# A change to a kernel

A Trainium2 kernel in raw Bass. Each change is traced through the code before it is run; then its result is given, and at the end why.

## The inputs

From the reference program:

~~~python
D_MODEL = 1024
BATCH = 1
SEQ = 512
DEPTH = 1
GLA_HEADS = 4
GLA_DK = 64
GLA_DV = 128
GLA_LOWRANK = 16
GLA_GATE_NORM = 16.0
GLA_CHUNK = 64
SWA_HEADS = 8
SWA_KV_HEADS = 2
SWA_HD = 64
WINDOW = 128
ROPE_THETA = 500000.0
ROPE_DIMS = SWA_HD // 4
N_GROUPS = 4
EXPERTS_PER_GROUP = 8
TOP_K_IN_GROUP = 2
D_EXPERT = 256
EPS = 1e-6
GLA_WIDTH = GLA_HEADS * GLA_DV
SWA_WIDTH = SWA_HEADS * SWA_HD
MIX_WIDTH = GLA_WIDTH + SWA_WIDTH
IN_SIZES = (GLA_HEADS * GLA_DK,
            GLA_HEADS * GLA_DK,
            GLA_WIDTH,
            GLA_WIDTH,
            GLA_LOWRANK,
            SWA_WIDTH,
            SWA_KV_HEADS * SWA_HD,
            SWA_KV_HEADS * SWA_HD)
IN_WIDTH = sum(IN_SIZES)
kernel_name = "hymba_gla_swa_sink_hier_moe_adaln"
_drawn_inputs = setup_inputs
def setup_inputs(seed: int = 0) -> dict:
    key = jax.random.key(seed)
    ks = jax.random.split(key, 24)
    D, L = D_MODEL, DEPTH
    nrm = lambda k, shape, s: jax.random.normal(k, shape, jnp.float32) * s
    return {
        "x": nrm(ks[0], (BATCH, SEQ, D), 1.0),
        "c": nrm(ks[1], (BATCH, D), 1.0),
        "positions": (jnp.arange(SEQ, dtype=jnp.int32)[None, :]
                      + jax.random.randint(ks[2], (BATCH, 1), 0, 1024, dtype=jnp.int32)),
        "ada_w": nrm(ks[3], (L, D, 6 * D), D ** -0.5),
        "ada_b": nrm(ks[4], (L, 6 * D), 0.02),
        "norm_mix_g": 1.0 + nrm(ks[5], (L, D), 0.02),
        "w_in": nrm(ks[6], (L, D, IN_WIDTH), D ** -0.5),
        "gla_w_a2": nrm(ks[7], (L, GLA_LOWRANK, GLA_HEADS * GLA_DK), GLA_LOWRANK ** -0.5),
        "gla_b_a2": nrm(ks[8], (L, GLA_HEADS * GLA_DK), 0.02),
        "gla_norm_g": 1.0 + nrm(ks[9], (L, GLA_HEADS, GLA_DV), 0.02),
        "swa_sinks": nrm(ks[10], (L, SWA_HEADS), 0.5),
        "w_out": nrm(ks[11], (L, MIX_WIDTH, D), MIX_WIDTH ** -0.5),
        "norm_ffn_g": 1.0 + nrm(ks[12], (L, D), 0.02),
        "w_grp": nrm(ks[13], (L, D, N_GROUPS), D ** -0.5),
        "b_grp": nrm(ks[14], (L, N_GROUPS), 0.01),
        "w_exp": nrm(ks[15], (L, D, N_GROUPS * EXPERTS_PER_GROUP), D ** -0.5),
        "b_exp": nrm(ks[16], (L, N_GROUPS * EXPERTS_PER_GROUP), 0.01),
        "w_gate": nrm(ks[17], (L, N_GROUPS, EXPERTS_PER_GROUP, D, D_EXPERT), D ** -0.5),
        "w_up": nrm(ks[18], (L, N_GROUPS, EXPERTS_PER_GROUP, D, D_EXPERT), D ** -0.5),
        "w_down": nrm(ks[19], (L, N_GROUPS, EXPERTS_PER_GROUP, D_EXPERT, D), D_EXPERT ** -0.5),
        "final_norm_g": 1.0 + nrm(ks[20], (D,), 0.02),
    }
def setup_inputs(seed=0):
    import zlib
    import numpy as np
    out = dict(_drawn_inputs(seed))
    spreads = {}
    factors = {'gla_b_a2': 5.789,
     'gla_norm_g': 7.24,
     'swa_sinks': 17.935,
     'b_grp': 20.055,
     'b_exp': 20.404,
     'final_norm_g': 9.08,
     'norm_ffn_g': 4.301}
    for name, (base, spread) in spreads.items():
        noise = np.random.default_rng([zlib.crc32(name.encode()), seed]).standard_normal(out[name].shape)
        drawn = base * np.exp(spread * noise) if base else spread * noise
        out[name] = __import__('jax').numpy.asarray(drawn.astype(out[name].dtype))
    for name, factor in factors.items():
        out[name] = (out[name] * factor).astype(out[name].dtype)
    return out
~~~

## The kernel

This version passes the check below. Parts that the changes do not touch are left out, as marked.

~~~python
from contextlib import ExitStack
import numpy as np
import concourse.bass as bass
from concourse import mybir
P = 128
SEQ, D = 512, 1024
NB = SEQ // P
KD = D // P
GH, DK, DV, RANK = 4, 64, 128, 16
CHUNK = 64
SH, SKV, HD = 8, 2, 64
ROPE = HD // 4
# ... lines 13 to 15 left out
NE = NG * EPG
F = 256
FC = F // P
# ... lines 19 to 26 left out
NCH = len(CHUNKS)
PARTS = [1, 0, 2, 4, 3, 5]
# ... lines 29 to 41 stand in the diff
AX = mybir.AxisListType.X
def _projected(n, first, second, mods=()):
    last = n + 1 == NB
    return ([first, ("gla_decay", n), ("probs_turn", n), second, *mods, ("gla_operands", n)] +
# ... lines 46 to 62 left out
     ("norm2", 3), ("router", 2), ("places", 1), ("h_turn", 3), ("router", 3), ("places", 2), ("places", 3)]
)
# ... lines 65 to 71 stand in the diff
                 final_norm_g, out):
    h_rows = nc.dram_tensor("h_rows", [2 * SEQ, D], F32, kind="Internal").ap()
    y_rows = nc.dram_tensor("y_rows", [2 * SEQ, D], F32, kind="Internal").ap()
    table = nc.dram_tensor("pair_table", [ROWS * NE, 1], I32, kind="Internal").ap()
    with ExitStack() as ctx:
        def sb(name, shape, dt=F32):
            return ctx.enter_context(nc.sbuf_tensor(name, shape, dt))
        def sem(name):
            return ctx.enter_context(nc.semaphore(name))
# ... lines 81 to 124 left out
        gt_f = sb("gt_f", [P, D])
        gla_g = sb("gla_g", [P, GH * DV])
        sqT = sb("sqT", [P, 4, P])
        skT = sb("skT", [P, SKV, NB, P])
# ... lines 129 to 134 stand in the diff
        r16 = sb("r16", [P, P])
        ind16 = sb("ind16", [P, 2])
        blockm = sb("blockm", [P, P])
        band = sb("band", [P, 2 * P])
        ones = sb("ones", [P, P])
# ... lines 140 to 152 left out
        ps = [ctx.enter_context(nc.psum_tensor(f"ps{i}", [P, 512], F32)) for i in range(8)]
# ... lines 154 to 171 left out
        turn_ready, turn_free, ang_ready, trig_ready = (
            sem(n) for n in ('turn_ready', 'turn_free', 'ang_ready', 'trig_ready'))
# ... lines 174 to 200 left out
            sem(n) for n in ('h_turned', 'h_col'))
        logits_ready, logits_read, pairs_marked, places_ready = (
# ... lines 203 to 232 stand in the diff
            sem(n) for n in ('y_in3', 'y1_added', 'y2_added', 'y_squared'))
        y_mean, y_rstd, ynorm, out_done = (
# ... lines 235 to 240 left out
        gate_v = w_gate.rearrange("l g e (p k) f -> (l g e) p (k f)", k=KD)
        up_v = w_up.rearrange("l g e (p k) f -> (l g e) p (k f)", k=KD)
        down_v = w_down.rearrange("l g e (k p) d -> (l g e) p k d", p=P)
        SLOT = 2 * KD * F + FC * D
        slot = [ring[:, i * SLOT:(i + 1) * SLOT] for i in range(3)] + [wide[:, 0:SLOT]]
        wg_sb = [t[:, 0:KD * F].rearrange("p (k f) -> p k f", k=KD) for t in slot]
        wu_sb = [t[:, KD * F:2 * KD * F].rearrange("p (k f) -> p k f", k=KD) for t in slot]
        wd_sb = [t[:, 2 * KD * F:SLOT].rearrange("p (k d) -> p k d", k=FC) for t in slot]
# ... lines 249 to 255 stand in the diff
        rt = hreg[:, 3 * D:4 * D]
        mixT = [ring[:, at_c[0] + i * D:at_c[0] + (i + 1) * D].rearrange("p (k t) -> p k t", k=KD) for i in range(2)]
        sq2t = ring[:, at_c[0] + 2 * D:at_c[0] + 3 * D]
# ... lines 259 to 264 left out
        eidx = sb("eidx", [P, NE])
        gkey = sb("gkey", [P, NG])
# ... lines 267 to 285 stand in the diff
        y_sb = [[ring[:, (2 * b + r) * D:(2 * b + r + 1) * D] for r in range(2)] for b in range(NB)]
        x_in = [x_in0, x_in1, x_in2, x_in3]
# ... lines 288 to 293 left out
        def bank_of(stage):
            return stage[2] if stage[0:2] == ("proj", 0) else TURN[stage] % 2
# ... lines 296 to 300 left out
        def _(sp):
# ... lines 302 to 341 left out
            def expert(e, u):
                gates(e, u)
                sp.dma_start(wd_sb[u], down_v[e]).then_inc(wd_sem[u], 16)
# ... lines 345 to 356 left out
            sp.wait_ge(out_proj_done, 2 * NB)
            sp.wait_ge(squares2, 2 * NB)
# ... lines 359 to 367 stand in the diff
                    e = SLOTS * j + u
                    sp.wait_ge(e_gate_up, SLOTS * (j - 1) + u + 1)
                    gates(e, u)
                    sp.wait_ge(e_down, SLOTS * (j - 1) + u + 1)
# ... lines 372 to 392 stand in the diff
            for b in range(NB):
                for r in range(2):
                    sp.dma_start(y_sb[b][r], y_rows[r * SEQ + b * P:r * SEQ + (b + 1) * P, :])\
                        .then_inc(y_in[r][b], 16)
            for b in range(NB):
                for i in range(2):
                    cols = slice(512 * i, 512 * (i + 1))
                    sp.wait_ge(ynorm, 2 * b + i + 1)
                    sp.dma_start(out_v[b][:, cols], xres[:, b, cols]).then_inc(out_done, 16)
            sp.wait_ge(out_done, 16 * 2 * NB)
        @block.gpsimd
        def _(pool):
            n_const = [0]
            def made(ins, wait=True):
                n_const[0] += 1
                ins.then_inc(consts, 1)
                if wait:
                    pool.wait_ge(consts, n_const[0])
# ... lines 411 to 428 left out
            made(pool.affine_select(out=ustrict[:, :], in_=ustrict[:, :], compare_op=ALU.is_ge, fill=0.0, base=-1,
                                    pattern=[[1, P]], channel_multiplier=-1))
# ... lines 431 to 434 left out
            made(pool.affine_select(out=band[:, 0:P], in_=band[:, 0:P], compare_op=ALU.is_ge, fill=-BIG, base=-1,
                                    pattern=[[1, P]], channel_multiplier=-1))
            made(pool.affine_select(out=band[:, P:2 * P], in_=band[:, P:2 * P], compare_op=ALU.is_ge, fill=-BIG,
                                    base=0, pattern=[[-1, P]], channel_multiplier=1))
            imp = dict(allow_small_or_imprecise_dtypes=True)
# ... lines 440 to 446 stand in the diff
                pool.wait_ge(ready, n)
                pool.tensor_tensor(rstd[:, o:o + i], ssq[:, o:o + i], halfm[:, 0:i], ALU.pow).then_inc(done, 1)
# ... lines 449 to 452 left out
            pool.dma_start(table.rearrange("(p a n) o -> p a (n o)", p=P, a=2),
                           padt.unsqueeze(1).broadcast_to([P, 2, ROWS * NE // P // 2])).then_inc(table_out, 16)
            for st in MIXER_ORDER:
# ... lines 456 to 459 left out
                elif st[0] == "places":
                    b = st[1]
                    pool.wait_ge(slot_ready, b + 1)
                    if b == 0:
                        pool.wait_ge(table_out, 16)
                    for i in (b, NB + b):
                        pool.indirect_dma_start(
                            out=table, out_offset=bass.IndirectOffsetOnAxis(ap=slot_i[:, i:i + 1], axis=0),
# ... lines 468 to 540 stand in the diff
        def _(act):
# ... lines 542 to 575 left out
            for st in MIXER_ORDER:
                kind = st[0]
                if kind in ("proj", "mod"):
                    r = TURN[st]
                    act.wait_ge(turn_ready, r + 1)
                    if kind == "proj":
# ... lines 582 to 584 left out
                        act.activation(proj[:, st[2], lo:hi], ps[bank_of(st)][:, 0:hi - lo], ACT.Copy)\
                            .then_inc(turn_free, 1)
                    else:
                        i = st[1]
                        part, cols = PARTS[i // 2], slice((i % 2) * PC, (i % 2 + 1) * PC)
# ... lines 590 to 596 stand in the diff
                elif kind == "decay_logit":
                    act.wait_ge(logit_ready, 1)
                    act.activation(loga[:, 0:2, :], ps[2][:, :].rearrange("p (b n) -> p b n", b=2), ACT.Copy)\
# ... lines 600 to 674 left out
                elif kind == "h_turn":
                    b = st[1]
                    for i in range(2):
                        act.wait_ge(h_turned, 2 * b + i + 1)
                        act.activation(hcT[:, 4 * i:4 * i + 4, :], ps[i][:, :].rearrange("p (k t) -> p k t", k=4),
                                       ACT.Copy).then_inc(h_col, 1)
# ... lines 681 to 686 left out
            act.wait_ge(router_step, 1)
# ... lines 688 to 722 stand in the diff
                for i in range(2):
                    cols = slice(512 * i, 512 * (i + 1))
                    act.wait_ge(y2_added, 2 * b + i + 1)
                    act.activation(y_sb[b][0][:, cols], xres[:, b, cols], ACT.Square, scale=D ** -0.5,
                                   accum_out=ssq[:, 8 + 4 * i + b:9 + 4 * i + b]).then_inc(y_squared, 1)
        @block.vector
        def _(dve):
            links = [0]
            def link(ins):
                links[0] += 1
                ins.then_inc(chain, 1)
                dve.wait_ge(chain, links[0])
# ... lines 735 to 816 left out
            for st in MIXER_ORDER:
# ... lines 818 to 989 left out
                elif kind == "gla_output":
# ... lines 991 to 993 left out
                    for h in range(GH):
                        dve.scalar_tensor_tensor(out=state[0:CHUNK, h, :], in0=state[CHUNK:P, h, :],
                                                 scalar=dec[CHUNK:P, 2 * h + 1:2 * h + 2], in1=kv[CHUNK:P, h, :],
                                                 op0=ALU.mult, op1=ALU.add).then_inc(gla_state, 1)
# ... lines 998 to 1002 left out
                    dve.tensor_tensor(proj[:, n, CV:CG].rearrange("p (h v) -> p h v", h=GH),
                                      ps[2][:, :].rearrange("p (h v) -> p h v", h=GH),
                                      rstd[:, 4:8].unsqueeze(2).broadcast_to([P, GH, DV]), ALU.mult)\
                                          .then_inc(gla_normed, 1)
            dve.tensor_tensor(eg, lg[:, :, 0:NG], gmax.unsqueeze(2).broadcast_to([P, NB, NG]), ALU.subtract)\
# ... lines 1008 to 1072 stand in the diff
                for i in range(2):
                    cols = slice(512 * i, 512 * (i + 1))
                    dve.scalar_tensor_tensor(out=y1[:, cols], in0=y1[:, cols], scalar=topw[:, 0, b:b + 1],
                                             in1=xres[:, b, cols], op0=ALU.mult, op1=ALU.add).then_inc(y1_added, 1)
                for i in range(2):
                    cols = slice(512 * i, 512 * (i + 1))
# ... lines 1079 to 1081 left out
                    dve.scalar_tensor_tensor(out=xres[:, b, cols], in0=y2[:, cols], scalar=topw[:, 1, b:b + 1],
                                             in1=y1[:, cols], op0=ALU.mult, op1=ALU.add).then_inc(y2_added, 1)
            def finish(b):
                dve.wait_ge(y_squared, 2 * b + 2)
                dve.scalar_tensor_tensor(out=ssq[:, 8 + b:9 + b], in0=ssq[:, 8 + b:9 + b], scalar=EPS,
                                         in1=ssq[:, 12 + b:13 + b], op0=ALU.add, op1=ALU.add).then_inc(y_mean, 1)
# ... lines 1088 to 1100 left out
        def _(pe):
# ... lines 1102 to 1141 left out
            for st in MIXER_ORDER:
# ... lines 1143 to 1313 left out
                elif kind == "places":
# ... lines 1315 to 1323 left out
                    pe.matmul(here, ustrict[:, :], cnt[:, b, :], start=b == 0, stop=True).then_inc(places_ready, 1)
                    if b == NB - 1:
                        pe.wait_ge(slot_ready, b)
                        for a in range(NB):
                            mm = pe.matmul(ps[2][:, 0:NE], ones[:, :], cnt[:, a, :],
                                           start=a == 0, stop=a == NB - 1)
                        mm.then_inc(places_ready, 1)
            def turn_tile(src, done):
# ... lines 1332 to 1375 stand in the diff
            group(0, first=True)
# ... lines 1377 to 1396 stand in the diff
def kernel(**inputs):
# ... lines 1398 to 1409 left out
~~~

## The check

Each version is built for the chip and then run in the instruction-level simulator with its race detector on. The run must end, and the outputs must be finite and agree with the reference within bounds. A version can fail by a data race, a semaphore race, a deadlock, NaN or inf, wrong values, a read of memory that it has not written, or a refusal by the build. The simulator fills memory that was never written with NaN and refuses most reads of bytes that still belong to an earlier tile.

## Change 1, to the kernel above

~~~diff
--- before.py
+++ after.py
@@ -29,13 +29,14 @@
 PC = 512
 NPC = 2 * len(PARTS)
 KH = KD // 2
-CAP = 96
-EXTRA = -(-SEQ // CAP) - 1
-ROWS = (EXTRA + 1) * CAP
+TILE = 64
+DEEP = SEQ // TILE - 1
+ROWS = SEQ
+XT = 2 * SEQ // TILE - 1
 PAD = 8192
 BIG = 1.0e30
 SLOTS = 4
-AHEAD = 3
+NP = NE // 2
 F32, I32, U32 = mybir.dt.float32, mybir.dt.int32, mybir.dt.uint32
 ALU = mybir.AluOpType
 ACT = mybir.ActivationFunctionType
@@ -65,7 +66,7 @@
 FIRST = [0, 2, 1, 3] + list(range(4, NPC))
 X_BANK = [4, 5, 6, 3, 4, 5, 6, 4]
 SMALL = 16 * 9
-CONSTS = 38
+CONSTS = 39
 TURN = {s: n for n, s in enumerate(s for s in MIXER_ORDER if s[0] in ("proj", "mod"))}
 def layer_kernel(nc, x, c, positions, ada_w, ada_b, norm_mix_g, w_in, gla_w_a2, gla_b_a2, gla_norm_g,
                  swa_sinks, w_out, norm_ffn_g, w_grp, b_grp, w_exp, b_exp, w_gate, w_up, w_down,
@@ -129,6 +130,7 @@
         lowT = sb("lowT", [32, SEQ])
         wa2 = sb("wa2", [RANK + 1, GH * DK])
         fin_g = amp_f
+        gt_fh = gt_f[:, 0:D // 2]
         ident = sb("ident", [P, P])
         causal = sb("causal", [P, P])
         u16 = sb("u16", [P, P])
@@ -203,30 +205,27 @@
             sem(n) for n in ('logits_ready', 'logits_read', 'pairs_marked', 'places_ready'))
         slot_ready, router_step, router_exps, table_set = (
             sem(n) for n in ('slot_ready', 'router_step', 'router_exps', 'table_set'))
-        table_out, ids_out, tab_in = (
-            sem(n) for n in ('table_out', 'ids_out', 'tab_in'))
+        table_out, ids_out, tab_in, extra_ready = (
+            sem(n) for n in ('table_out', 'ids_out', 'tab_in', 'extra_ready'))
         w_in0, w_in1, w_in2, w_in3 = (
             sem(n) for n in ('w_in0', 'w_in1', 'w_in2', 'w_in3'))
         wd_in0, wd_in1, wd_in2, wd_in3 = (
             sem(n) for n in ('wd_in0', 'wd_in1', 'wd_in2', 'wd_in3'))
-        hg_init, idx_ready, pair_ready, dma_let = (
-            sem(n) for n in ('hg_init', 'idx_ready', 'pair_ready', 'dma_let'))
-        gath0, gath1, gath2, gath3 = (
-            sem(n) for n in ('gath0', 'gath1', 'gath2', 'gath3'))
+        hg_init, ids_ready, idx_ready, pair_ready = (
+            sem(n) for n in ('hg_init', 'ids_ready', 'idx_ready', 'pair_ready'))
+        dma_let, gath0, gath1 = (
+            sem(n) for n in ('dma_let', 'gath0', 'gath1'))
         scat0, scat1, scat2, scat3 = (
             sem(n) for n in ('scat0', 'scat1', 'scat2', 'scat3'))
         e_turned, e_tokens_dve, e_tokens_act, e_gate_up = (
             sem(n) for n in ('e_turned', 'e_tokens_dve', 'e_tokens_act', 'e_gate_up'))
-        e_silu, e_act, e_down, e_out = (
-            sem(n) for n in ('e_silu', 'e_act', 'e_down', 'e_out'))
-        ov_w, ov_idx, ov_gath = (
-            sem(n) for n in ('ov_w', 'ov_idx', 'ov_gath'))
-        ov_turned, ov_copied, ov_gate_up, ov_silu = (
-            sem(n) for n in ('ov_turned', 'ov_copied', 'ov_gate_up', 'ov_silu'))
-        ov_act, ov_down, ov_out, ov_scat = (
-            sem(n) for n in ('ov_act', 'ov_down', 'ov_out', 'ov_scat'))
-        ov_free, ov_done = (
-            sem(n) for n in ('ov_free', 'ov_done'))
+        e_silu, e_act, e_act_turned, e_act_copied = (
+            sem(n) for n in ('e_silu', 'e_act', 'e_act_turned', 'e_act_copied'))
+        e_down, e_out = (
+            sem(n) for n in ('e_down', 'e_out'))
+        ov_ids, ov_idx, ov_free, ov_done = (
+            sem(n) for n in ('ov_ids', 'ov_idx', 'ov_free', 'ov_done'))
+        pe_let = sem('pe_let')
         fg_in, y_in0, y_in1, y_in2 = (
             sem(n) for n in ('fg_in', 'y_in0', 'y_in1', 'y_in2'))
         y_in3, y1_added, y2_added, y_squared = (
@@ -249,7 +248,8 @@
         w_sem = [w_in0, w_in1, w_in2, w_in3]
         wd_sem = [wd_in0, wd_in1, wd_in2, wd_in3]
         h_stored = [h_st0, h_st1, h_st2, h_st3]
-        gath = [gath0, gath1, gath2, gath3]
+        gath = [gath0, gath1]
+        y_halves = y_rows.rearrange("r (a d) -> (r a) d", a=2)
         scat = [scat0, scat1, scat2, scat3]
         hb = hreg[:, 0:2 * D].rearrange("p (a d) -> p a d", a=2)
         hcT = hreg[:, 2 * D:3 * D].rearrange("p (k t) -> p k t", k=KD)
@@ -267,19 +267,30 @@
         ekey = sb("ekey", [P, NE])
         slot_i = sb("slot_i", [P, 2 * NB], I32)
         pair_i = sb("pair_i", [P, 2 * NB], I32)
-        steps = sb("steps", [P, EXTRA])
-        extra_i = sb("extra_i", [P, 1], I32)
-        ids = rt[0:CAP, 704:704 + NE].bitcast(I32)
-        now = rt[0:CAP, 800:808].bitcast(I32).rearrange("p (u a) -> p u a", u=4)
+        halves = sb("halves", [P, 1])
+        nths = rt[:, 924:924 + XT]
+        depths = rt[:, 940:940 + DEEP]
+        extra_i = rt[:, 948:949].bitcast(I32)
+        xtile_i = rt[:, 950:950 + 2 * XT].bitcast(I32).rearrange("p (a n) -> p a n", a=2)
+        ids = rt[:, 640:640 + NE].bitcast(I32)
+        scat_ids = rt[:, 672:672 + NE].bitcast(I32)
+        gath_ids = rt[:, 704:704 + NP].bitcast(I32)
+        now = rt[:, 720:726].bitcast(I32)
+        xids = rt[:, 726:728].bitcast(I32)
+        xrun = rt[:, 736:736 + 4 * NE].rearrange("p (a n) -> p a n", a=4)
+        xcol = rt[:, 864:864 + 4 * XT].rearrange("p (a n) -> p a n", a=4)
         EOFF = [0]
         def take(n):
             EOFF[0] += n
             return pflat[:, EOFF[0] - n:EOFF[0]]
-        hg = [take(D)[0:CAP, :] for i in range(4)]
-        heT = [take(KD * CAP).rearrange("p (k t) -> p k t", k=KD) for i in range(2)]
-        eo = [take(D)[0:CAP, :] for i in range(2)]
-        sg = [take(FC * CAP) for i in range(2)]
-        eact = [take(FC * CAP).rearrange("p (c t) -> p c t", c=FC) for i in range(2)]
+        hg = [take(D) for i in range(2)]
+        heT = [take(KD * P).rearrange("p (k t) -> p k t", k=KD) for i in range(2)]
+        eo = [take(D // 2) for i in range(SLOTS)]
+        sg = [take(F)[TILE:P, :] for i in range(2)]
+        eact = [take(F)[0:TILE, :] for i in range(2)]
+        eactT = [take(FC * TILE).rearrange("p (c t) -> p c t", c=FC) for i in range(2)]
+        xmask = take(XT * NE).rearrange("p (t n) -> p t n", t=XT)
+        xdeep = take(DEEP * NE).rearrange("p (n m) -> p n m", n=NE)
         assert EOFF[0] <= NB * WIN
         padt = shared(1, 2048, ROWS * NE // P // 2).bitcast(I32)
         mo_t = shared(0, 3 * D, D)
@@ -359,9 +370,10 @@
             sp.wait_ge(x1_done, 2 * NB)
             expert(2, 2)
             sp.wait_ge(ids_out, 16 * 2 * NB)
-            sp.dma_start(ids, table[0:CAP * NE, :].rearrange("(q e) o -> q (e o)", e=NE))\
-                .then_inc(tab_in, 16)
-            sp.wait_ge(gath[2], 16)
+            for a in range(2):
+                sp.dma_start(ids[a * TILE:(a + 1) * TILE, :],
+                             table[0:TILE * NE, :].rearrange("(q e) o -> q (e o)", e=NE)).then_inc(tab_in, 16)
+            sp.wait_ge(gath[1], 16)
             expert(3, 3)
             def refill(j):
                 for u in range(SLOTS):
@@ -372,21 +384,25 @@
                     sp.dma_start(wd_sb[u], down_v[e]).then_inc(wd_sem[u], 16)
             with sp.Fori(1, NE // SLOTS) as j:
                 refill(j)
-            sp.wait_ge(router_step, 3)
-            extra = sp.value_load(extra_i[0:1, 0:1], min_val=0, max_val=EXTRA)
+            sp.wait_ge(extra_ready, 1)
+            extra = sp.value_load(extra_i[0:1, 0:1], min_val=0, max_val=XT)
             with sp.If(extra > 0):
-                sp.wait_ge(e_down, NE)
+                sp.wait_ge(e_down, NE - SLOTS + 1)
+                sp.sem_inc(ov_free, 1)
                 with sp.Fori(0, extra) as m:
-                    with sp.Fori(0, NE) as e:
-                        sp.wait_ge(ov_free, m * NE + e + 1)
-                        sp.dma_start(slot[0][:, 0:KD * F], gate_v[e]).then_inc(ov_w, 16)
-                        sp.dma_start(slot[0][:, KD * F:2 * KD * F], up_v[e]).then_inc(ov_w, 16)
-                        sp.dma_start(wd_sb[0], down_v[e]).then_inc(ov_w, 16)
-                        with nc.allow_non_contiguous_dma("one id a place"):
-                            sp.dma_start(now[:, 0, 1:2], table[bass.ds((m + 1) * CAP * NE, CAP * NE), :]
+                    e = sp.value_load(xtile_i[0:1, 0, bass.ds(m, 1)], min_val=0, max_val=NE - 1)
+                    at = sp.value_load(xtile_i[0:1, 1, bass.ds(m, 1)], min_val=0, max_val=DEEP * TILE * NE)
+                    sp.wait_ge(ov_free, m + 1)
+                    sp.dma_start(slot[0][:, 0:KD * F], gate_v[e]).then_inc(w_sem[0], 16)
+                    sp.dma_start(slot[0][:, KD * F:2 * KD * F], up_v[e]).then_inc(w_sem[0], 16)
+                    sp.dma_start(wd_sb[0], down_v[e]).then_inc(wd_sem[0], 16)
+                    with nc.allow_non_contiguous_dma("one id a place"):
+                        for a in range(2):
+                            sp.dma_start(xids[a * TILE:(a + 1) * TILE, 0:1],
+                                         table[bass.ds(at, TILE * NE), :]
                                          .rearrange("(q e) o -> q (e o)", e=NE)[:, bass.ds(e, 1)])\
-                                             .then_inc(ov_idx, 16)
-                sp.wait_ge(ov_free, extra * NE + 1)
+                                .then_inc(ov_ids, 16)
+                sp.wait_ge(ov_free, extra + 1)
                 sp.sem_inc(ov_done, 1)
             for i in range(4):
                 sp.wait_ge(scat[i], 16 * (NE // 4))
@@ -440,7 +456,8 @@
             made(pool.iota(eidx[:, :], pattern=[[1, NE]], base=0, channel_multiplier=0, **imp))
             made(pool.iota(ekey[:, :], pattern=[[-1, NE]], base=NE, channel_multiplier=0, **imp))
             made(pool.iota(gkey[:, :], pattern=[[-1, NG]], base=NG, channel_multiplier=0, **imp))
-            made(pool.iota(steps[:, :], pattern=[[CAP, EXTRA]], base=CAP, channel_multiplier=0, **imp))
+            made(pool.memset(halves[:, :], 1.0))
+            made(pool.memset(halves[0:TILE, :], 0.0))
             made(pool.iota(pair_i[:, :], pattern=[[P, 2 * NB]], base=0, channel_multiplier=1))
             assert n_const[0] == CONSTS, n_const[0]
             def power(o, i, ready, n, done):
@@ -468,73 +485,79 @@
                             in_=pair_i[:, i:i + 1], in_offset=None).then_inc(ids_out, 16)
                 elif st == ("out_proj", 3, 0):
                     pool.wait_ge(mix_copied, 2 * NB)
-                    for i in range(4):
+                    for i in range(2):
                         pool.memset(hg[i], 0.0).then_inc(hg_init, 1)
+                    pool.iota(depths, pattern=[[TILE, DEEP]], base=TILE, channel_multiplier=0, **imp)\
+                        .then_inc(hg_init, 1)
+                    pool.iota(nths, pattern=[[1, XT]], base=0, channel_multiplier=0, **imp).then_inc(hg_init, 1)
             for b in range(NB):
                 pool.wait_ge(h_stored[b], 2 * 16)
             pool.wait_ge(hg_init, 4)
-            pool.wait_ge(tab_in, 16)
-            last_pair = pool.to_reg(2 * SEQ - 1)
+            pool.wait_ge(tab_in, 2 * 16)
+            pairs = ids.rearrange("p (n a) -> p a n", a=2)
+            for a in range(2):
+                pool.tensor_copy(gath_ids[a * TILE:(a + 1) * TILE, :], pairs[a * TILE:(a + 1) * TILE, a, :])\
+                    .then_inc(ids_ready, 1)
+            pool.tensor_scalar(scat_ids, ids, 2.0, halves[:, 0:1], ALU.mult, ALU.add).then_inc(ids_ready, 1)
+            pool.wait_ge(ids_ready, 3)
+            last_row = pool.to_reg(2 * SEQ - 1)
+            last_half = pool.to_reg(4 * SEQ - 1)
             def hold():
                 pool.sem_inc(dma_let, 1)
-            def pick(e, u):
-                pool.tensor_copy(now[:, u, 0:1], ids[:, bass.ds(e, 1)]).then_inc(idx_ready, 1)
-            def gather(from_ids, u):
-                pool.indirect_dma_start(out=hg[u], out_offset=None, in_=h_rows,
+            def gather(rows, from_ids, into, done):
+                pool.indirect_dma_start(out=into, out_offset=None, in_=h_rows,
                                         in_offset=bass.IndirectOffsetOnAxis(ap=from_ids, axis=0),
-                                        bounds_check=last_pair, oob_is_err=False).then_inc(gath[u], 16)
-            def scatter(e, u, src, done):
-                pool.indirect_dma_start(out=y_rows, out_offset=bass.IndirectOffsetOnAxis(ap=now[:, u, 1:2], axis=0),
-                                        in_=src, in_offset=None, bounds_check=last_pair, oob_is_err=False)\
+                                        bounds_check=last_row, oob_is_err=False).then_inc(done, 16)
+            def scatter(at, src, done):
+                pool.indirect_dma_start(out=y_halves, out_offset=bass.IndirectOffsetOnAxis(ap=at, axis=0),
+                                        in_=src, in_offset=None, bounds_check=last_half, oob_is_err=False)\
                     .then_inc(done, 16)
-            for e in range(AHEAD):
-                gather(ids[:, e:e + 1], e)
-            def step(e, u, j, first=False, last=False):
+            for i in range(2):
+                gather(P, gath_ids[:, i:i + 1], hg[i], gath[i])
+            def pair_ahead(n, i):
+                there = n if isinstance(n, int) else pool.snap(n + 0)
+                pool.wait_ge(e_turned, n - 1)
+                pool.tensor_copy(now[:, 4 + i:5 + i], gath_ids[:, bass.ds(there, 1)]).then_inc(idx_ready, 1)
+                pool.wait_ge(idx_ready, n - 1)
+                hold()
+                gather(P, now[:, 4 + i:5 + i], hg[i], gath[i])
+            def give(e, u, j, first):
                 here = e if isinstance(e, int) else pool.snap(e + 0)
-                if not (last and u >= 1):
-                    ahead = e + AHEAD if isinstance(e, int) else pool.snap(e + AHEAD)
-                    into = (u + AHEAD) % 4
-                    if not (first and u == 0):
-                        pool.wait_ge(e_turned, e)
-                        hold()
-                    pick(ahead, into)
-                    pool.wait_ge(idx_ready, e + 1)
-                    hold()
-                    gather(now[:, into, 0:1], into)
                 if not first:
                     pool.wait_ge(scat[u], 16 * j)
                     hold()
-                pool.tensor_copy(now[:, u, 1:2], ids[:, bass.ds(here, 1)]).then_inc(pair_ready, 1)
+                pool.tensor_copy(now[:, u:u + 1], scat_ids[:, bass.ds(here, 1)]).then_inc(pair_ready, 1)
                 pool.wait_ge(pair_ready, e + 1)
-                pool.wait_ge(e_out, 2 * (e + 1))
+                pool.wait_ge(e_out, e + 1)
                 hold()
-                scatter(e, u, eo[u % 2], scat[u])
-            for u in range(SLOTS):
-                step(u, u, 0, first=True)
+                scatter(now[:, u:u + 1], eo[u], scat[u])
+            def group(j, first=False, last=False):
+                for u in range(SLOTS):
+                    if u % 2 == 0 and not last:
+                        pair_ahead(2 * j + 2 + u // 2, u // 2)
+                    give(SLOTS * j + u, u, j, first)
+            group(0, first=True)
             with pool.Fori(1, NE // SLOTS - 1) as j:
-                for u in range(SLOTS):
-                    step(SLOTS * j + u, u, j)
-            for u in range(SLOTS):
-                step(NE - SLOTS + u, u, NE // SLOTS - 1, last=True)
-            pool.wait_ge(router_step, 3)
-            extra = pool.value_load(extra_i[0:1, 0:1], min_val=0, max_val=EXTRA)
+                group(j)
+            group(NE // SLOTS - 1, last=True)
+            pool.wait_ge(extra_ready, 1)
+            extra = pool.value_load(extra_i[0:1, 0:1], min_val=0, max_val=XT)
             with pool.If(extra > 0):
                 for i in range(4):
                     pool.wait_ge(scat[i], 16 * (NE // 4))
-                pool.sem_inc(ov_free, 1)
                 with pool.Fori(0, extra) as m:
-                    with pool.Fori(0, NE) as e:
-                        n = m * NE + e
-                        pool.wait_ge(ov_idx, (n + 1) * 16)
-                        hold()
-                        pool.indirect_dma_start(out=hg[0], out_offset=None, in_=h_rows,
-                                                in_offset=bass.IndirectOffsetOnAxis(ap=now[:, 0, 1:2], axis=0),
-                                                bounds_check=last_pair, oob_is_err=False).then_inc(ov_gath, 16)
-                        pool.wait_ge(ov_out, (n + 1) * 2)
-                        hold()
-                        scatter(e, 0, eo[0], ov_scat)
-                        pool.wait_ge(ov_scat, (n + 1) * 16)
-                        pool.sem_inc(ov_free, 1)
+                    pool.wait_ge(ov_ids, (m + 1) * 32)
+                    hold()
+                    pool.tensor_scalar(xids[:, 1:2], xids[:, 0:1], 2.0, halves[:, 0:1], ALU.mult, ALU.add)\
+                        .then_inc(ov_idx, 1)
+                    pool.wait_ge(ov_idx, m + 1)
+                    hold()
+                    gather(TILE, xids[0:TILE, 0:1], hg[0][0:TILE, :], gath[0])
+                    pool.wait_ge(e_out, m + NE + 1)
+                    hold()
+                    scatter(xids[:, 1:2], eo[0], scat[0])
+                    pool.wait_ge(scat[0], (m + NE // SLOTS + 1) * 16)
+                    pool.sem_inc(ov_free, 1)
             for b in range(NB):
                 power(8 + b, 1, y_mean, b + 1, y_rstd)
         @block.scalar
@@ -590,7 +613,11 @@
                         dst = {2: gt_a, 4: gt_f, 3: sh_f, 5: gt_f}[part]
                         if part == 5:
                             act.wait_ge(amp_ready, 1)
-                        act.activation(dst[:, cols], ps[bank_of(st)][:, :], ACT.Copy).then_inc(turn_free, 1)
+                        if part == 5:
+                            rows = slice((i % 2) * TILE, (i % 2 + 1) * TILE)
+                            act.activation(gt_fh[rows, :], ps[bank_of(st)][rows, :], ACT.Copy).then_inc(turn_free, 1)
+                        else:
+                            act.activation(dst[:, cols], ps[bank_of(st)][:, :], ACT.Copy).then_inc(turn_free, 1)
                 elif kind == "low_turn":
                     act.wait_ge(low_turned, 1)
                     act.activation(lowT[0:RANK, :], ps[7][0:RANK, :], ACT.Copy).then_inc(low_ready, 1)
@@ -688,35 +715,41 @@
             act.activation(rt[:, 0:16], rt[:, 0:16], ACT.Exp).then_inc(router_exps, 1)
             act.wait_ge(router_step, 2)
             act.activation(rt[:, 32:36], rt[:, 32:36], ACT.Exp).then_inc(router_exps, 1)
-            def turn(e, u):
-                act.wait_ge(e_turned, e + 1)
-                act.activation(heT[u % 2][:, 4:8, :], ps[1][:, 0:4 * CAP].rearrange("p (k t) -> p k t", k=4),
-                               ACT.Copy).then_inc(e_tokens_act, 1)
+            def turn(n, i):
+                act.wait_ge(e_turned, n + 1)
+                act.activation(heT[i][:, 4:8, :], ps[1][:, :].rearrange("p (k t) -> p k t", k=4), ACT.Copy)\
+                    .then_inc(e_tokens_act, 1)
             def silu(e, u):
                 act.wait_ge(e_gate_up, e + 1)
-                act.activation(sg[u % 2], ps[2 + u % 2][:, 0:FC * CAP], ACT.Silu).then_inc(e_silu, 1)
-            def group(j, first=False, last=False):
+                act.activation(sg[u % 2], ps[2 + u % 2][0:TILE, 0:F], ACT.Silu).then_inc(e_silu, 1)
+            def hidden(e, u):
+                act.wait_ge(e_act_turned, e + 1)
+                act.activation(eactT[u % 2], ps[6 + u % 2][:, 0:FC * TILE].rearrange("p (c t) -> p c t", c=FC),
+                               ACT.Copy).then_inc(e_act_copied, 1)
+            def group(j, last=False):
                 for u in range(SLOTS):
                     e = SLOTS * j + u
                     silu(e, u)
-                    if not (last and u == SLOTS - 1):
-                        turn(e + 1, u + 1)
+                    if u % 2 and not (last and u == SLOTS - 1):
+                        turn(2 * j + (u + 1) // 2, (u + 1) // 2 % 2)
+                    hidden(e, u)
             turn(0, 0)
-            group(0, first=True)
+            group(0)
             with act.Fori(1, NE // SLOTS - 1) as j:
                 group(j)
             group(NE // SLOTS - 1, last=True)
-            act.wait_ge(router_step, 3)
-            extra = act.value_load(extra_i[0:1, 0:1], min_val=0, max_val=EXTRA)
+            act.wait_ge(extra_ready, 1)
+            extra = act.value_load(extra_i[0:1, 0:1], min_val=0, max_val=XT)
             with act.If(extra > 0):
                 with act.Fori(0, extra) as m:
-                    with act.Fori(0, NE) as e:
-                        n = m * NE + e
-                        act.wait_ge(ov_turned, n + 1)
-                        act.activation(heT[0][:, 4:8, :], ps[1][:, 0:4 * CAP].rearrange("p (k t) -> p k t", k=4),
-                                       ACT.Copy).then_inc(ov_copied, 1)
-                        act.wait_ge(ov_gate_up, n + 1)
-                        act.activation(sg[0], ps[2][:, 0:FC * CAP], ACT.Silu).then_inc(ov_silu, 1)
+                    act.wait_ge(e_turned, m + NP + 1)
+                    act.activation(heT[0][:, 4:8, 0:TILE], ps[1][:, :].rearrange("p (k t) -> p k t", k=4)[:, :, 0:TILE],
+                                   ACT.Copy).then_inc(e_tokens_act, 1)
+                    act.wait_ge(e_gate_up, m + NE + 1)
+                    act.activation(sg[0], ps[2][0:TILE, 0:F], ACT.Silu).then_inc(e_silu, 1)
+                    act.wait_ge(e_act_turned, m + NE + 1)
+                    act.activation(eactT[0], ps[6][:, 0:FC * TILE].rearrange("p (c t) -> p c t", c=FC), ACT.Copy)\
+                        .then_inc(e_act_copied, 1)
             act.wait_ge(h_ready, 2 * NB)
             act.dma_start(fin_g[:, :], final_norm_g.unsqueeze(0).broadcast_to([P, D])).then_inc(fg_in, 16)
             for b in range(NB):
@@ -1008,65 +1041,70 @@
                 .then_inc(router_step, 1)
             dve.tensor_tensor(e12, t2, t1, ALU.subtract).then_inc(router_step, 1)
             dve.wait_ge(places_ready, NB + 1)
-            link(dve.tensor_reduce(col(48)[:, 0:1], ps[2][:, 0:NE], AX, ALU.max))
-            link(dve.tensor_scalar(rt[:, 52:52 + EXTRA], steps[:, :], col(48)[:, 0:1], None, ALU.is_lt))
-            link(dve.tensor_reduce(col(60)[:, 0:1], rt[:, 52:52 + EXTRA], AX, ALU.add))
-            dve.tensor_copy(extra_i[:, :], col(60)[:, 0:1]).then_inc(router_step, 1)
+            runs, more = xrun[:, 0, :], xrun[:, 1, :]
+            dve.wait_ge(hg_init, 4)
+            link(dve.tensor_tensor(xdeep, ps[2][:, 0:NE].unsqueeze(2).broadcast_to([P, NE, DEEP]),
+                                   depths.unsqueeze(1).broadcast_to([P, NE, DEEP]), ALU.is_gt))
+            dve.tensor_reduce(more, xdeep, AX, ALU.add).then_inc(router_step, 1)
+            dve.wait_ge(router_step, 3)
+            link(dve.tensor_tensor_scan(runs, ones[:, 0:NE], more, 0.0, ALU.mult, ALU.add))
+            link(dve.tensor_copy(extra_i, runs[:, NE - 1:NE]))
+            link(dve.tensor_tensor(xmask, runs.unsqueeze(1).broadcast_to([P, XT, NE]),
+                                   nths.unsqueeze(2).broadcast_to([P, XT, NE]), ALU.is_le))
+            link(dve.tensor_reduce(xcol[:, 0, :], xmask, AX, ALU.add))
+            link(dve.tensor_tensor(xmask, xmask, more.unsqueeze(1).broadcast_to([P, XT, NE]), ALU.mult))
+            link(dve.tensor_reduce(xcol[:, 1, :], xmask, AX, ALU.add))
+            link(dve.tensor_tensor(xcol[:, 2, :], nths, xcol[:, 1, :], ALU.subtract))
+            link(dve.tensor_scalar(xcol[:, 3, :], xcol[:, 2, :], float(TILE * NE), float(TILE * NE),
+                                   ALU.mult, ALU.add))
+            link(dve.tensor_copy(xtile_i[:, 0, :], xcol[:, 0, :]))
+            dve.tensor_copy(xtile_i[:, 1, :], xcol[:, 3, :]).then_inc(extra_ready, 1)
             dve.wait_ge(router_exps, 2)
             link(dve.tensor_reduce(gate, eg, AX, ALU.add))
             link(dve.tensor_scalar(col(36), e12, 1.0, None, ALU.add))
             link(dve.tensor_tensor(col(36), col(36), gate, ALU.mult))
             link(dve.reciprocal(topw[:, 0, :], col(36)))
             dve.tensor_tensor(topw[:, 1, :], topw[:, 0, :], e12, ALU.mult)
-            def turn(e, u):
-                dve.wait_ge(e_turned, e + 1)
-                dve.tensor_copy(heT[u % 2][:, 0:4, :], ps[0][:, 0:4 * CAP].rearrange("p (k t) -> p k t", k=4))\
+            def turn(n, i):
+                dve.wait_ge(e_turned, n + 1)
+                dve.tensor_copy(heT[i][:, 0:4, :], ps[0][:, :].rearrange("p (k t) -> p k t", k=4))\
                     .then_inc(e_tokens_dve, 1)
             def product(e, u):
                 dve.wait_ge(e_silu, e + 1)
-                dve.tensor_tensor(eact[u % 2], sg[u % 2].rearrange("p (c t) -> p c t", c=FC),
-                                  ps[2 + u % 2][:, FC * CAP:2 * FC * CAP].rearrange("p (c t) -> p c t", c=FC),
-                                  ALU.mult).then_inc(e_act, 1)
+                dve.tensor_tensor(eact[u % 2], sg[u % 2], ps[2 + u % 2][TILE:P, 0:F], ALU.mult).then_inc(e_act, 1)
             def give(e, u, j, first):
                 dve.wait_ge(e_down, e + 1)
-                if not (first and u < 2):
-                    dve.wait_ge(scat[(u + 2) % 4], 16 * (j if u < 2 else j + 1))
-                for i in range(2):
-                    cols = slice(512 * i, 512 * (i + 1))
-                    dve.tensor_tensor(eo[u % 2][:, cols], ps[4 + 2 * (u % 2) + i][0:CAP, :], gt_f[0:CAP, cols],
-                                      ALU.mult).then_inc(e_out, 1)
+                if not first:
+                    dve.wait_ge(scat[u], 16 * j)
+                dve.tensor_tensor(eo[u], ps[4 + u % 2][:, :], gt_fh, ALU.mult).then_inc(e_out, 1)
             def group(j, first=False, last=False):
                 for u in range(SLOTS):
                     e = SLOTS * j + u
                     product(e, u)
-                    if not (last and u == SLOTS - 1):
-                        turn(e + 1, u + 1)
-                    if not (first and u == 0):
-                        give(e - 1, (u + 3) % 4, j - 1 if u == 0 else j, first)
+                    if u % 2 and not (last and u == SLOTS - 1):
+                        turn(2 * j + (u + 1) // 2, (u + 1) // 2 % 2)
+                    if u:
+                        give(e - 1, u - 1, j, first)
+                    elif not first:
+                        give(e - 1, SLOTS - 1, j - 1, isinstance(j, int) and j == 1)
             turn(0, 0)
             group(0, first=True)
-            with dve.Fori(1, NE // SLOTS - 1) as j:
+            group(1)
+            with dve.Fori(2, NE // SLOTS - 1) as j:
                 group(j)
             group(NE // SLOTS - 1, last=True)
-            give(NE - 1, 3, NE // SLOTS - 1, False)
-            dve.wait_ge(router_step, 3)
-            extra = dve.value_load(extra_i[0:1, 0:1], min_val=0, max_val=EXTRA)
+            give(NE - 1, SLOTS - 1, NE // SLOTS - 1, False)
+            extra = dve.value_load(extra_i[0:1, 0:1], min_val=0, max_val=XT)
             with dve.If(extra > 0):
                 with dve.Fori(0, extra) as m:
-                    with dve.Fori(0, NE) as e:
-                        n = m * NE + e
-                        dve.wait_ge(ov_turned, n + 1)
-                        dve.tensor_copy(heT[0][:, 0:4, :], ps[0][:, 0:4 * CAP].rearrange("p (k t) -> p k t", k=4))\
-                            .then_inc(ov_copied, 1)
-                        dve.wait_ge(ov_silu, n + 1)
-                        dve.tensor_tensor(eact[0], sg[0].rearrange("p (c t) -> p c t", c=FC),
-                                          ps[2][:, FC * CAP:2 * FC * CAP].rearrange("p (c t) -> p c t", c=FC),
-                                          ALU.mult).then_inc(ov_act, 1)
-                        dve.wait_ge(ov_down, n + 1)
-                        for i in range(2):
-                            cols = slice(512 * i, 512 * (i + 1))
-                            dve.tensor_tensor(eo[0][:, cols], ps[4 + i][0:CAP, :], gt_f[0:CAP, cols], ALU.mult)\
-                                .then_inc(ov_out, 1)
+                    dve.wait_ge(e_turned, m + NP + 1)
+                    dve.tensor_copy(heT[0][:, 0:4, 0:TILE],
+                                    ps[0][:, :].rearrange("p (k t) -> p k t", k=4)[:, :, 0:TILE])\
+                        .then_inc(e_tokens_dve, 1)
+                    dve.wait_ge(e_silu, m + NE + 1)
+                    dve.tensor_tensor(eact[0], sg[0], ps[2][TILE:P, 0:F], ALU.mult).then_inc(e_act, 1)
+                    dve.wait_ge(e_down, m + NE + 1)
+                    dve.tensor_tensor(eo[0], ps[4][:, :], gt_fh, ALU.mult).then_inc(e_out, 1)
             def add_experts(b):
                 y1, y2 = y_sb[b]
                 dve.wait_ge(y_in[0][b], 16)
@@ -1332,44 +1370,57 @@
                 for i in range(2):
                     for k in range(4 * i, 4 * i + 4):
                         rows = src.rearrange("t (p k) -> t k p", k=KD)[:, k, :]
-                        mm = pe.transpose(ps[i][:, (k % 4) * CAP:(k % 4 + 1) * CAP], rows, ident[0:CAP, 0:CAP])
+                        mm = pe.transpose(ps[i][:, (k % 4) * P:(k % 4 + 1) * P], rows, ident[:, :])
                 mm.then_inc(done, 1)
-            def gate_up(bank, w, u, hx, done):
-                for m, wt in enumerate((wg_sb[w], wu_sb[w])):
-                    for f in range(FC):
-                        o = (m * FC + f) * CAP
-                        for k in range(KD):
-                            mm = pe.matmul(ps[bank][:, o:o + CAP], wt[:, k, f * P:(f + 1) * P], hx[:, k, :],
-                                           start=k == 0, stop=k == KD - 1)
+            def gate_up(bank, w, hx, done):
+                for k in range(KD):
+                    pe.matmul(ps[bank][0:TILE, 0:F], hx[:, k, :], wg_sb[w][:, k, :], start=k == 0, stop=k == KD - 1)
+                    mm = pe.matmul(ps[bank][TILE:P, 0:F], hx[:, k, :], wu_sb[w][:, k, :], start=k == 0,
+                                   stop=k == KD - 1)
+                mm.then_inc(done, 1)
+            def turn_hidden(bank, a, done):
+                for f in range(FC):
+                    mm = pe.transpose(ps[bank][:, f * TILE:(f + 1) * TILE], a[:, f * P:(f + 1) * P],
+                                      ident[0:TILE, 0:TILE])
                 mm.then_inc(done, 1)
             def down_tile(bank, w, a, done):
-                for i in range(2):
-                    for f in range(FC):
-                        mm = pe.matmul(ps[bank + i][0:CAP, :], a[:, f, :], wd_sb[w][:, f, 512 * i:512 * (i + 1)],
-                                       start=f == 0, stop=f == FC - 1)
+                for f in range(FC):
+                    for i in range(2):
+                        mm = pe.matmul(ps[bank][i * TILE:(i + 1) * TILE, :], a[:, f, :],
+                                       wd_sb[w][:, f, 512 * i:512 * (i + 1)], start=f == 0, stop=f == FC - 1)
                 mm.then_inc(done, 1)
-            def turn(e, u, j):
-                pe.wait_ge(gath[u], 16 * (j + 1))
-                turn_tile(hg[u], e_turned)
+            def turn(n, i, j):
+                pe.wait_ge(gath[i], 16 * (j + 1))
+                turn_tile(hg[i], e_turned)
             def down(e, u, j, first):
-                pe.wait_ge(e_act, e + 1)
+                pe.wait_ge(e_act_copied, e + 1)
                 pe.wait_ge(wd_sem[u], 16 * (j + 1))
                 if not (first and u < 2):
-                    pe.wait_ge(e_out, 2 * (e - 1))
-                down_tile(4 + 2 * (u % 2), u, eact[u % 2], e_down)
+                    pe.wait_ge(e_out, e - 1)
+                down_tile(4 + u % 2, u, eactT[u % 2], e_down)
+            def hidden(e, u):
+                pe.wait_ge(e_act, e + 1)
+                pe.sem_inc(pe_let, 1)
+                turn_hidden(6 + u % 2, eact[u % 2], e_act_turned)
             def group(j, first=False, last=False):
                 for u in range(SLOTS):
                     e = SLOTS * j + u
-                    pe.wait_ge(e_tokens_act, e + 1)
-                    pe.wait_ge(e_tokens_dve, e + 1)
+                    if u % 2 == 0:
+                        pe.wait_ge(e_tokens_act, 2 * j + u // 2 + 1)
+                        pe.wait_ge(e_tokens_dve, 2 * j + u // 2 + 1)
                     pe.wait_ge(w_sem[u], 32 * (j + 1))
                     if not (first and u < 2):
                         pe.wait_ge(e_act, e - 1)
-                    gate_up(2 + u % 2, u, u, heT[u % 2], e_gate_up)
-                    if not (last and u == SLOTS - 1):
-                        turn(e + 1, (u + 1) % 4, j + 1 if u == SLOTS - 1 else j)
-                    if not (first and u == 0):
-                        down(e - 1, (u + 3) % 4, j - 1 if u == 0 else j, first)
+                    gate_up(2 + u % 2, u, heT[u // 2][:, :, (u % 2) * TILE:(u % 2 + 1) * TILE], e_gate_up)
+                    if u == 1:
+                        turn(2 * j + 1, 1, j)
+                    elif u == 3 and not last:
+                        turn(2 * j + 2, 0, j + 1)
+                    if u:
+                        down(e - 1, u - 1, j, first)
+                    elif not first:
+                        down(e - 1, SLOTS - 1, j - 1, False)
+                    hidden(e, u)
             pe.wait_ge(slot_ready, NB)
             pe.wait_ge(router_step, 3)
             turn(0, 0, 0)
@@ -1377,20 +1428,24 @@
             with pe.Fori(1, NE // SLOTS - 1) as j:
                 group(j)
             group(NE // SLOTS - 1, last=True)
-            down(NE - 1, 3, NE // SLOTS - 1, False)
-            extra = pe.value_load(extra_i[0:1, 0:1], min_val=0, max_val=EXTRA)
+            down(NE - 1, SLOTS - 1, NE // SLOTS - 1, False)
+            pe.wait_ge(extra_ready, 1)
+            extra = pe.value_load(extra_i[0:1, 0:1], min_val=0, max_val=XT)
             with pe.If(extra > 0):
-                pe.wait_ge(e_out, 2 * NE)
+                pe.wait_ge(e_out, NE)
                 with pe.Fori(0, extra) as m:
-                    with pe.Fori(0, NE) as e:
-                        n = m * NE + e
-                        pe.wait_ge(ov_gath, (n + 1) * 16)
-                        turn_tile(hg[0], ov_turned)
-                        pe.wait_ge(ov_copied, (n + 1) * 2)
-                        pe.wait_ge(ov_w, (n + 1) * 48)
-                        gate_up(2, 0, 0, heT[0], ov_gate_up)
-                        pe.wait_ge(ov_act, n + 1)
-                        down_tile(4, 0, eact[0], ov_down)
+                    pe.wait_ge(gath[0], (m + NP // 2 + 1) * 16)
+                    turn_tile(hg[0], e_turned)
+                    pe.wait_ge(e_tokens_act, m + NP + 1)
+                    pe.wait_ge(e_tokens_dve, m + NP + 1)
+                    pe.wait_ge(w_sem[0], (m + NE // SLOTS + 1) * 32)
+                    gate_up(2, 0, heT[0][:, :, 0:TILE], e_gate_up)
+                    pe.wait_ge(e_act, m + NE + 1)
+                    pe.sem_inc(pe_let, 1)
+                    turn_hidden(6, eact[0], e_act_turned)
+                    pe.wait_ge(e_act_copied, m + NE + 1)
+                    pe.wait_ge(wd_sem[0], (m + NE // SLOTS + 1) * 16)
+                    down_tile(4, 0, eactT[0], e_down)
 _INS = ["x", "c", "positions", "ada_w", "ada_b", "norm_mix_g", "w_in", "gla_w_a2", "gla_b_a2", "gla_norm_g",
         "swa_sinks", "w_out", "norm_ffn_g", "w_grp", "b_grp", "w_exp", "b_exp", "w_gate", "w_up", "w_down",
         "final_norm_g"]
~~~

### Trace

1. The diff, hunk by hunk.
- Constants: `TILE = 64`, `DEEP = 7`, `ROWS = 512`, `XT = 15`, `NP = 16`, `CONSTS = 39`.
- `gt_fh`: a [128, 512] view of `gt_f`. Semaphores: `extra_ready`, `ids_ready`, `e_act_turned`, `e_act_copied`, `ov_ids`, `pe_let` are new; there are now two `gath`.
- `y_halves` is [2048, 512]. Views in `rt` (columns 640 to 980). `take` gives `hg`, `heT`, `eo`, `sg` (partitions 64 to 127), `eact` (0 to 63), `eactT`, `xmask`, `xdeep`.
- SP: `ids` is loaded twice, and the overflow loop runs over `xtile_i`.
- Pool: two `halves` memsets, iotas, `gath_ids`, `scat_ids`, `pair_ahead`, `give`.
- ACT: part 5 goes into `gt_fh`; `silu` writes `sg`; `hidden` reads banks 6 and 7.
- DVE: the overflow plan; `product`; `give` reads banks 4 and 5; `group(1)` is peeled; the wait `router_step >= 3` before `value_load` is removed.
- PE: `gate_up` works in two column halves; `turn_hidden`, `down_tile` and `pe_let`.

2. Counts. One `made` is removed and two are added: 38 - 1 + 2 = 39, matching `CONSTS`. `hg_init` gets two memsets and two iotas, 4, as waited on by Pool and DVE. `router_step` still ends at 3, now raised by the reduce that reads `ps[2]`, and PE waits for 3 before its first turn. `take` sums to 2048 + 2048 + 2048 + 512 + 512 + 256 + 480 + 224 = 8128 elements. `WIN` is left out; the old sum was 8448, so the assert holds.

3. Layout of `rt`. `ids` 640–672, `scat_ids` 672–704, `gath_ids` 704–720, `now` 720–726, `xids` 726–728, `xrun` 736–864, `xcol` 864–924, `nths` 924–939, `depths` 940–947, `extra_i` 948, `xtile_i` 950–980. No two overlap. Does the router use columns 640 and up? Those lines are left out. The iotas into 924–947 run at `("out_proj", 3, 0)`, so the question stays open.

4. Operand legality. `product` reads `sg` at partitions 64 to 127 and `ps[..][TILE:P]` at 64 to 127: one SBUF input, one PSUM input. `silu` reads PSUM partitions 0 to 63 and writes SBUF 64 to 127. The Trainium skill does not say whether ScalarE may shift partitions, so this is a build risk. `pool.tensor_scalar(scat_ids, ids, 2.0, halves...)` takes I32 data with an F32 pointer scalar; 2·8192 + 1 is below 2^24. The scan reads `ones` and `more`, both starting at partition 0.

5. PSUM groups. In `gate_up` two groups are open in one bank, partitions 0–63 and 64–127. The Trainium skill, "PSUM — Partial Sum Buffer", states that a first matmul clears bits only on the quadrants it writes, so the groups are independent. `down_tile` has the same form. `turn_hidden` writes two transposes into bank 6 or 7, columns 0–64 and 64–128, and nothing accumulates there.

6. Bank reuse in the main loop.
- Banks 2/3: `gate_up(e)` waits `e_act >= e - 1`, which is product e-2; that product follows silu e-2 through `e_silu`. Within e, ACT reads partitions 0–63 and DVE reads 64–127 afterwards.
- Banks 6/7: `hidden(e)` overwrites what ACT copied for e-2. PE has already waited `e_act_copied >= e` in `down(e-1)`. For e = 4 that is `down(3)` with count 4, which covers copy 2.
- Banks 4/5: `e_out >= e - 1` covers give e-2. Expert 3 is handled in group 1 with `first` False and waits for 2.
- Banks 0/1: turn 1 at u = 1 follows the token waits for 1 at u = 0. Turn 2 at u = 3 follows the waits for 2 at u = 2.

7. SBUF reuse.
- `heT[0]` gets pair 2 after `e_turned >= 3`. PE issues that turn after `gate_up` of experts 0 to 3, and the Trainium skill, "TensorE: Matmul & The Clock Gate", has matmuls completing in program order.
- `sg[0]` for e = 2 follows `e_gate_up >= 3`, which followed `e_act >= 1`.
- `eact[0]` for e = 2: `e_silu` follows `gate_up(2)`, which was issued after `turn_hidden(0)`.
- `eactT[0]` for e = 2 follows `e_act_turned >= 3`, issued after `down(0)`.
- `eo[u]`: DVE waits `scat[u] >= 16*j`. For e = 3 the peeled group passes `first` True, which is the first use. For e = 7 the wait is `scat[3] >= 16`.
- `hg[i]`: `pair_ahead(2)` waits `e_turned >= 1`. It overwrites `now[:, 4]` at n = 4 after `e_turned >= 3`, and turn 2 waited `gath[0] >= 32`, so the earlier gather has finished.

8. Deadlock? Pool order in group 0: `pair_ahead(2)`, give 0 (`e_out >= 1`), give 1, `pair_ahead(3)` (`e_turned >= 2`), give 2. PE turn 2 at u = 3 needs only `pair_ahead(2)`. Turn 3, at group 1 u = 1, needs `pair_ahead(3)`, which comes after give 1; that needs `down(1)`, issued at u = 2, and DVE give 1 after product 2. On ACT at u = 1 the order is silu, turn, `hidden`, against PE's `gate_up`, turn, `down(0)`, `hidden`; `down(0)` needs copy 0, issued at u = 0. SP waits `gath[1] >= 16`, met by the first gathers. Totals are `gath[0]` 128, `e_turned` 16, `scat[u]` 128, and the overflow waits continue from these. No cycle forms.

9. Ids. Both halves of `ids` hold places 0–63. `gath_ids` takes even experts on the top half and odd experts on the bottom, matching `heT[u // 2]` halves. `scat_ids` = 2·id + half matches `y_halves` and the `gt_fh` rows (`i % 2` picks the column half). Padding of 8192 exceeds both bounds. `wait_ge(ids_ready, 3)` orders the Pool reads.

10. Overflow plan. Average load is 32 pairs per expert, and the scaled biases make a count above 64 plausible, so this path probably runs. With `more` = [1, 0, 2]: runs = 1, 1, 3. Tile 1 maps to expert 2 with depth 0, `at` = 2048; tile 2 has depth 1, `at` = 4096. That is correct. SP waits `e_down >= 29`, which covers `down(28)`, the last reader of slot 0. In the overflow turn, rows 64–127 of `hg[0]` are stale but written, and only columns 0:64 are copied. Bank 2 and bank 6 reuse is covered through `pe.wait_ge(e_out, NE)` and, per trip, through `ov_free` feeding `ov_ids`.

11. DVE's own read of `extra_i`. It is written under `link`, so the removed `router_step` wait is replaced. `xtile_i[:, 0]` is linked as well; the last copy raises `extra_ready`, which SP waits on. `topw[:, 1, :]` has no increment and is read much later on the same engine, with waits in between.

12. Semaphore ambiguity. `tab_in` and `ov_ids` are waited on only at the full 32. `ov_free` is raised first by SP, then by Pool after `ov_ids`, which follows SP's wait. In the overflow, the `w_sem[0]` loads start after the wait for 256 has passed, since `down(28)` follows it. Refill loads follow `e_gate_up`. For PE register use in the loop, no limit can be counted here.

13. Weighing. No printed line gives a certain fault. The possible ones are, in order: a build refusal (partition-shifted `silu`, registers), a clash of `nths`/`depths` with unseen router columns, and an ordering complaint in the overflow path. The riskiest new access is the early overflow reload of slot 0, closed by `sp.wait_ge(e_down, NE - SLOTS + 1)`. The forecast is a pass, with moderate confidence.

Verdict before the run: it passes the check (chance of passing: 62 in 100).

### Result

The version failed with a data race.

~~~text
RaceCondition: Serialization hazard (Pool instruction with Q7 core 0 reading SBUF partitions 64-79 then Pool instruction with Q7 core 4 reading SBUF partitions 64-79): the earlier instruction is Pool instruction #69 and engine Pool is only synchronized with Pool instructions through #61 when the current instruction issues; two Q7 cores both reading, or both writing, the same 16 SBUF partitions at the same time can corrupt data and hang the Pool engine (seen on trn2 hardware). Make the Pool engine wait for the earlier instruction's completion before it issues the current one.
Earlier instruction:
I-470 :  PL TensorCopy out=[dt.int32@hreg_set+265920:[[4096, 64], [1, 16]]] in=[dt.int32@hreg_set+265857:[[4096, 64], [2, 16]]]  update:S[ids_ready]++1
Current instruction:
I-471 :  PL TensorScalarPtr out=[dt.int32@hreg_set+3744:[[4096, 128], [1, 32]]] in=[dt.int32@hreg_set+3712:[[4096, 128], [1, 32]], 2, dt.float32@halves_set:[[1, 128], [1, 1]]] op0=AluOpType.mult reverse0=False op1=AluOpType.add reverse1=False apply_transpose=False is_tensor_scalar_addr=False is_scalar_tensor_tensor=False is_tensor_tensor_scan=False negate_second_output=False  update:S[ids_ready]++1
~~~

## Trying a fix

The earlier instruction, Pool #69, is the second `tensor_copy` into `gath_ids`, `a = 1`. Its output offset 265920 is 64·4096 + 3776, so it starts at partition 64. Its Q7 cores are counted from there, and core 0 serves partitions 64-79. The current instruction is the `tensor_scalar` into `scat_ids` over 128 partitions, whose core 4 serves the same 64-79. The only wait, `pool.wait_ge(ids_ready, 3)`, comes after both, so both may read those partitions of `ids` together. The new half-height copy set this off. A repair must wait for both copies before `tensor_scalar`. The copies themselves touch disjoint halves. The `halves` memsets are separated by `made`, and the other printed new Pool compute operands start at partition 0.

~~~diff
--- before.py
+++ after.py
@@ -499,4 +499,5 @@
                 pool.tensor_copy(gath_ids[a * TILE:(a + 1) * TILE, :], pairs[a * TILE:(a + 1) * TILE, a, :])\
                     .then_inc(ids_ready, 1)
+            pool.wait_ge(ids_ready, 2)
             pool.tensor_scalar(scat_ids, ids, 2.0, halves[:, 0:1], ALU.mult, ALU.add).then_inc(ids_ready, 1)
             pool.wait_ge(ids_ready, 3)
~~~

The two copies raise `ids_ready` to exactly 2, so the new wait ends and both are complete before the full-height read issues. The third increment follows that wait, and the later wait for 3 still holds. No count or space total changes. The remaining risk is a second fault hidden so far: the expert loop and overflow path come after this point, with many new semaphores and `rt` columns. A pass is somewhat more likely than not. Chance of passing: 66 in 100.

The patched version passed the check.

The run confirms that one wait for 2 clears the report and that nothing later fails in the simulator; a chip was not run. It does not show whether the overflow branch was taken. The patch cures the fault, gives up the overlap of copies and `tensor_scalar`, and no other printed place needs it. "must wait for both copies" is too strong: the `a = 0` copy starts at partition 0, so only `a = 1` collides.

## Why change 1 failed

The deciding rule comes from the message: two Q7 cores must not both read, or both write, the same 16 partitions at once. The Trainium skill, "GPSIMD Engine Reference", adds that consecutive Pool instructions are no barrier between the cores.

Before the change, the Pool copies out of `ids` in `pick` and `step` started at partition 0, so the same core served the same partitions each time. The message says that the overlap can corrupt data and hang the Pool engine, as seen on trn2 hardware.

The trace in hindsight. Step 9 closed the place with "`wait_ge(ids_ready, 3)` orders the Pool reads." That wait orders the three instructions before the gathers, not against each other. The step assumed that back-to-back Pool instructions which only read `ids` and write disjoint columns need no wait. Step 4 checked the `tensor_scalar` for dtype and value range only, not against its neighbours.

The printed code showed a copy on `[a * TILE:(a + 1) * TILE]` and, with no wait, an instruction on all 128 partitions of `ids`. The constants show the habit that was missed: `made` waits by default.

Step 2's "the reduce that reads `ps[2]`" is wrong: the `ALU.is_gt` comparison reads `ps[2]`, and the reduce reads `xdeep`. The order holds, because `link` waits for the comparison. Step 13's "No printed line gives a certain fault" was false as well: the fault lay in these printed Pool lines, and none of the listed risks named them. The patched version left `silu`, `nths`, `depths` and the slot 0 reload as they were, and passed the simulator.

To carry over. When two GpSimd compute instructions both read, or both write, the same partitions through operands that start at different partitions, check that Pool waits for the earlier one's completion before it issues the later one, even where both only read and even where they are not neighbours; a wait after both orders only what follows it.
